# A change to a kernel

A Trainium2 kernel in raw Bass. Each change is traced through the code before it is run; then its result is given, and at the end why.

## The inputs

From the reference program:

~~~python
D_MODEL = 2048
BATCH = 1
SEQ = 256
DEPTH = 1
RET_HEADS = 4
RET_QK_DIM = 64
RET_V_DIM = 128
RET_WIDTH = RET_HEADS * RET_V_DIM
RET_CHUNK = 128
RET_COLS = 2 * RET_HEADS * RET_QK_DIM + 2 * RET_WIDTH
RWKV_HEADS = 8
RWKV_HEAD_DIM = 64
RWKV_WIDTH = RWKV_HEADS * RWKV_HEAD_DIM
RWKV_DECAY_RANK = 96
RWKV_A_RANK = 96
RWKV_GATE_RANK = 256
RWKV_GN_EPS = 64e-5
RWKV_COLS = 3 * RWKV_WIDTH + RWKV_DECAY_RANK + RWKV_A_RANK + RWKV_GATE_RANK
MOBA_HEADS = 8
MOBA_HEAD_DIM = 128
MOBA_WIDTH = MOBA_HEADS * MOBA_HEAD_DIM
MOBA_BLOCK = 256
MOBA_TOPK = 3
MOBA_Q_CHUNK = 32
MOBA_COLS = 3 * MOBA_WIDTH
NEG_INF = -1e30
MIX_WIDTH = RET_WIDTH + RWKV_WIDTH + MOBA_WIDTH
IN_COLS = RET_COLS + RWKV_COLS + MOBA_COLS
D_FF = 5632
CONV_WIDTH = 3
NORM_EPS = 1e-6
D_MIX = D_MODEL
D_FOURIER = D_MIX // 2
N_FOURIER_GROUPS = 4
FOURIER_GROUP = D_FOURIER // N_FOURIER_GROUPS
D_MLSTM = D_MIX - D_FOURIER
N_MLSTM_HEADS = 4
HEAD_V = D_MLSTM // N_MLSTM_HEADS
HEAD_QK = HEAD_V // 2
def setup_inputs(seed=0):
    out = dict(first_inputs(seed))
    for name, value in second_inputs(seed + 1).items():
        if name != "x":
            out[name + "_2"] = value
    return out
def setup_inputs(seed=0):
    import zlib
    import numpy as np
    out = dict(_drawn_inputs(seed))
    spreads = {}
    factors = {'rwkv_w_up': 8.0,
     'rwkv_a0': 8.0,
     'rwkv_k_k': 8.0,
     'rwkv_k_a': 8.0,
     'rwkv_ln_w': 8.0,
     'rwkv_ln_b': 8.0,
     'ffn_conv_b': 8.0,
     'norm_mix': 3.687,
     'norm_ffn': 3.528,
     'norm1_w_2': 8.0,
     'mlstm_norm_w_2': 28.191,
     'norm2_w_2': 8.0,
     'b_conv_2': 8.0,
     'norm_f_w_2': 7.708}
    for name, (base, spread) in spreads.items():
        noise = np.random.default_rng([zlib.crc32(name.encode()), seed]).standard_normal(out[name].shape)
        drawn = base * np.exp(spread * noise) if base else spread * noise
        out[name] = __import__('jax').numpy.asarray(drawn.astype(out[name].dtype))
    for name, factor in factors.items():
        out[name] = (out[name] * factor).astype(out[name].dtype)
    return out
~~~

## The kernel

This version passes the check below. Parts that the changes do not touch are left out, as marked.

~~~python
from contextlib import ExitStack, contextmanager
import numpy as np
import concourse.bass as bass
from concourse import mybir
F32 = mybir.dt.float32
F32R = mybir.dt.float32r
ALU = mybir.AluOpType
ACT = mybir.ActivationFunctionType
AX_X = mybir.AxisListType.X
P = 128
S = 256
D = 2048
KT = D // P
DFF = 5632
NFF = DFF // 512
SLAB = 1024
RING = 4
GS = KT // 2
EPS = 1e-6
EXP_HALF = float(np.exp(-0.5))
G_RR, G_RK, G_RV, G_LORA, G_TQK, G_TV, G_TG, G_MQ0, G_MK0, G_MV0, G_MQ1, G_MK1, G_MV1 = range(13)
MIX1 = 13
MIX2 = 8
B1_OUT = MIX1 * GS
B1_UP = B1_OUT + 4 * GS
B1_DOWN = B1_UP + 2 * NFF * GS
DOWN_HALF = NFF * 4
B2 = B1_DOWN + 2 * DOWN_HALF
B2_OUT = B2 + MIX2 * GS
B2_UP = B2_OUT + 4 * GS
# ... lines 31 to 45 left out
                  ("mfwd", 256), ("mbwd", 256), ("tri", 128), ("dft", 1024)]:
    TABS[_name] = (_at, _n)
    _at += _n
NTABS = _at
# ... lines 50 to 59 stand in the diff
def by_pe(u):
    return u < MIX_UNITS1[1] or MIX_UNITS2[0] <= u < MIX_UNITS2[1]
def ada_places(n0, units, spots):
    at = {}
    for u, spot in zip(range(*units), spots):
# ... lines 65 to 75 left out
def tables():
    t = np.zeros((P, NTABS), np.float32)
    def put(name, a):
        at, n = TABS[name]
        t[:, at:at + n] = np.asarray(a, np.float64).reshape(P, n)
    i = np.arange(P)
    row, col = i[:, None], i[None, :]
# ... lines 83 to 109 left out
        self.n, self.i, self.per, self.last = {}, None, {}, None
    def up(self, sem):
        self.n[sem] = self.n.get(sem, 0) + 1
        v = self.n[sem]
        self.last = (sem, v if self.i is None else v + self.per.get(sem, 0) * self.i)
        return sem, 1
    @contextmanager
    def loop(self, eng, count, per):
        before = dict(self.n)
# ... lines 119 to 121 left out
        for sem in set(self.n) | set(per):
# ... lines 123 to 125 left out
        self.i, self.per, self.last = None, {}, None
class Semaphores:
    def __init__(self, nc, ctx):
        def new(name):
            return ctx.enter_context(nc.semaphore(name))
# ... lines 131 to 133 left out
        self.step = new("step")
        self.a_act = new("a_act")
        self.a_done = new("a_done")
        self.acc_ready = new("acc_ready")
        self.ada_sum = new("ada_sum")
        self.ada_rows = new("ada_rows")
        self.sums_taken = new("sums_taken")
        self.psum_zero = new("psum_zero")
        self.ada_used = new("ada_used")
# ... lines 143 to 181 left out
        self.h_hi = new("h_hi")
        self.h_out = new("h_out")
        self.h_ready = new("h_ready")
# ... lines 185 to 191 left out
        self.kept = new("kept")
# ... lines 193 to 207 left out
        self.mix_split = new("mix_split")
# ... lines 209 to 217 left out
        self.ms_ready = new("ms_ready")
# ... lines 219 to 238 left out
        self.rw_mixed = new("rw_mixed")
        self.rw_out = new("rw_out")
        self.rw_self = new("rw_self")
# ... lines 242 to 246 left out
        self.slab_used = new("slab_used")
# ... lines 248 to 252 left out
        self.tabs_landed = new("tabs_landed")
# ... lines 254 to 258 left out
        self.u_ready = new("u_ready")
# ... lines 260 to 274 left out
def build(nc, wstream, adastream, x_in, cols_in, conv_in, tabs_in, rw_in, wg_in, out):
    ctx = ExitStack()
    with ctx:
        sem = Semaphores(nc, ctx)
# ... lines 279 to 293 left out
        hhi, _ = sb("hhi", [P, KT, S], F32R)
        hlo, _ = sb("hlo", [P, KT, S], F32R)
        ada_raw, _ = sb("ada_raw", [P, 2, 2048])
        acc, _ = sb("acc", [P, 2, 2, 256])
        cols, _ = sb("cols", [P, NCOLS])
        conv, _ = sb("conv", [P, 2, NFF, 32])
        modc, _ = sb("modc", [P, 192])
        cact, _ = sb("cact", [P, 32])
        tabs, _ = sb("tabs", [P, N_KEPT])
        colA, _ = sb("colA", [P, 16])
        mu1, _ = sb("mu1", [P, 20])
        cw, _ = sb("cw", [P, 32])
        small, _ = sb("small", [P, 256])
        rstd, _ = sb("rstd", [P, S])
# ... lines 308 to 310 left out
        xT, _ = sb("xT", [P, KT, S])
# ... lines 312 to 314 left out
        psum = ctx.enter_context(nc.psum_tensor("psum", [P, 8, 512], F32))
        bank = [psum[:, b, :] for b in range(8)]
# ... lines 317 to 319 left out
        def col(name, i, n=1):
            return cols[:, COLS[name] + i:COLS[name] + i + n]
        ident, ones, blk64 = tab("ident"), tab("ones"), tab("blk64")
# ... lines 323 to 328 left out
        def tiles(i):
            return page(i).rearrange("p (a s) -> p a s", s=S)
        def halves(i):
            return page(i).rearrange("p (a s) -> p a s", s=512)
        sums_at = 256
        ffn_sums = bank[7][:, 508:510]
        def start_place(k, s):
# ... lines 336 to 341 stand in the diff
        def flat(p):
            return psum[:, 2 * p:2 * p + 2, :].rearrange("p b s -> p (b s)")
        block = ctx.enter_context(nc.Block())
        def quarter(pg, h):
# ... lines 346 to 360 left out
        MIXED1 = [13, 15, 14, 2]
        def rows(h):
            return slice(64 * h, 64 * h + 64)
        def pe_mix1(pe, st, mm, part, spot):
# ... lines 365 to 385 stand in the diff
            pe.wait_ge(sem.lora_act, 1)
            for j in range(4):
                ins = mm(pair(2)[:, j, :], page(21)[:, j * P:(j + 1) * P], lo[:, 0, :], j % 2 == 0, True)
                if j == 3:
# ... lines 390 to 436 left out
            for t in range(4):
                def scores_of(src, banks, signal):
                    for h in range(2):
                        for kind, right in enumerate((4, 0)):
                            for b in range(2):
                                tok = slice(b * P, (b + 1) * P)
# ... lines 443 to 602 left out
            def moba_values(n):
                v = halves(MOBA[n][2])
                pe.wait_ge(sem.mo_pt, 4 * n + 4)
                pe.wait_ge(sem.kept, 6 + 3 * n)
# ... lines 607 to 623 left out
            fill(4)
            moba_values(1)
        def act_mix1(act, copy, fn, his):
            def kept(g, dst, f=ACT.Copy, scale=1.0):
# ... lines 628 to 639 stand in the diff
            fn(tiles(3)[:, 0, :], tiles(3)[:, 0, :], ACT.Tanh).then_inc(sem.lora_act, 1)
            fn(halves(3)[:, 1, :], halves(3)[:, 1, :], ACT.Sigmoid).then_inc(sem.lora_act, 1)
            act.wait_ge(sem.z_done, 1)
            for j in range(4):
                ins = fn(tiles(4)[:, j, :], pair(2)[:, j, :], ACT.Sigmoid, bias=col("w0", j))
# ... lines 645 to 654 left out
            fn(page(8), page(7), ACT.Exp).then_inc(sem.decays, 1)
            fn(page(9), page(7), ACT.Exp, scale=-1.0).then_inc(sem.decays, 1)
            act.wait_ge(sem.clx, 1)
            fn(page(4), page(4), ACT.Exp).then_inc(sem.decays, 1)
            his(G_TQK * GS + 8, G_TQK * GS + 9)
            act.wait_ge(sem.g_done, 1)
            copy(page(6), flat(2)).then_inc(sem.g_act, 1)
# ... lines 662 to 729 left out
            def moba_out(n):
                act.wait_ge(sem.mo_values, n + 1)
                copy(page(MOBA[n][3]), flat(2)).then_inc(sem.mo_out, 1)
# ... lines 733 to 749 left out
            for k, pg in enumerate(MIXED1):
                act.wait_ge(*((sem.ret_out, 1), (sem.rw_out, 1), (sem.mo_out, 1), (sem.mo_out, 2))[k])
                copy(hhi[:, 4 * k:4 * k + 4, :], tiles(pg)).then_inc(sem.mix_hi, 1)
        def dve_mix1(dve, at, st, tt, ts, stt, unit_rows):
# ... lines 754 to 767 stand in the diff
            for j in range(4):
                ts(tiles(10)[:, j, :], tiles(1)[:, j, :], col("k_k", j), None, ALU.mult).then_inc(*at.up(sem.kk0 if j == 3 else sem.step))
            dve.wait_ge(*one)
            V.memset(page(12).rearrange("p (c s) -> p c s", s=64)[:, :, 0:1], 0.0).then_inc(*at.up(sem.step))
            dve.wait_ge(sem.z_act, 1)
            ts(page(4), page(4), -EXP_HALF, None, ALU.mult).then_inc(*at.up(sem.step))
            dve.wait_ge(*at.last)
            V.tensor_tensor_scan(page(7), page(12), page(4), 0.0, ALU.mult, ALU.add).then_inc(*at.up(sem.cl))
            dve.wait_ge(*at.last)
            tt(page(4), page(7), page(4), ALU.subtract).then_inc(*at.up(sem.clx))
            unit_rows()
            dve.wait_ge(sem.a_act, 1)
            for j in range(4):
                ts(tiles(12)[:, j, :], tiles(5)[:, j, :], col("k_a", j), mu1[:, 16 + j:17 + j], ALU.mult, ALU.add).then_inc(*at.up(sem.step))
# ... lines 782 to 786 left out
            for j in range(4):
                ts(tiles(13)[:, j, :], tiles(13)[:, j, :], col("r_k", j), None, ALU.mult).then_inc(*at.up(sem.rk_ready if j == 3 else sem.step))
            dve.wait_ge(sem.kk_sum, 1)
            ts(page(11), flat(2), 1e-24, None, ALU.max).then_inc(*at.up(sem.kk_ms))
# ... lines 791 to 931 left out
            for k, pg in enumerate(MIXED1):
                dve.wait_ge(sem.mix_hi, k + 1)
                tt(hlo[:, 4 * k:4 * k + 4, :], tiles(pg), hhi[:, 4 * k:4 * k + 4, :].bitcast(F32),
                   ALU.subtract).then_inc(*at.up(sem.mix_split))
# ... lines 936 to 952 left out
        PARTS = ((pf0, 0, slice(0, S), 0), (pf1, 1, slice(P, S), 0), (pb1, 1, slice(0, S), 1), (pb0, 0, slice(0, P), 1))
        inv = page(22)[:, 0:512]
        floor_ = page(22)[:, 512:1024]
        hsq, hrms = page(13)[:, 0:512], page(13)[:, 512:768]
        mask_f, mask_b = page(20)[:, S:2 * S], page(20)[:, 0:S]
# ... lines 958 to 964 stand in the diff
                if g and (s == 3 or s == 1 and g < 7):
                    spot()
            def head_scores(h):
                if h == 0:
                    pe.wait_ge(sem.kept, kept2("k"))
# ... lines 970 to 1005 left out
                pe.wait_ge(sem.kept, kept2(("u0", "u1")[n // 2]))
# ... lines 1007 to 1085 left out
        def act_mix2(act, copy, fn, his):
            def kept(name):
                g = ORDER2.index(name)
                act.wait_ge(sem.slab_used, B2 + (g + 1) * GS)
                f, scale = (ACT.Sigmoid, 1.0) if name[0] == "g" else (ACT.Copy, P ** -0.5 if name == "q" else 1.0)
# ... lines 1091 to 1163 left out
        def dve_mix2(dve, at, st, tt, ts, stt, unit_rows):
            V = nc.vector
# ... lines 1166 to 1259 left out
                dve.wait_ge(sem.kept, kept2(("g0", "g1")[n]))
# ... lines 1261 to 1268 left out
        def _(sp):
            st = {"unit": 0}
            def slab(n, per=0, i=0):
                if n >= RING:
                    by_dve, v = lo_signal(n - RING)
                    sp.wait_ge(sem.lo2_ready if by_dve else sem.lo_ready, v + lo_per(n - RING, per) * i)
                sp.dma_start(raw[:, n % RING, :],
                             wstream[bass.ds(n + per * i, 1), :, :].rearrange("a p n -> (a p) n")
                             ).then_inc(sem.w_landed[n % RING], 16)
# ... lines 1278 to 1287 left out
            def mixer(n0, n1, first, units, spots):
                at = ada_places(first, units, spots)
                for n in range(n0, n1):
                    for u, s in at.get(n, ()):
                        assert u == st["unit"]
                        ada(s)
                    slab(n)
            def groups(n0, count, units, size=GS):
# ... lines 1296 to 1302 left out
                if count > 1:
                    u0 = st["unit"]
                    with sp.Fori(0, count - 1) as i:
                        body(n0 + size, i, size)
                    st["unit"] = u0 + per_turn * (count - 1)
            def down(n0, units):
                for half in range(2):
                    n = n0 + half * DOWN_HALF
# ... lines 1311 to 1345 stand in the diff
                             ).then_inc(sem.x_landed, 16)
            mixer(B1_OUT + GS, B1_UP, 0, MIX_UNITS1, SPOTS1)
            groups(B1_UP, NFF, {3: 0, 6: 1, GS + 3: 0, GS + 6: 1}, 2 * GS)
            down(B1_DOWN, True)
            for n in range(RING):
                slab(B2 + n)
            sp.wait_ge(sem.slab_used, B2)
            a, n = TABS["dft"]
            sp.dma_start(page(19), tabs_in[:, a:a + n]).then_inc(sem.tables2_landed, 16)
            a = TABS["mfwd"][0]
            sp.dma_start(page(20)[:, 0:640], tabs_in[:, a:a + 640]).then_inc(sem.tables2_landed, 16)
            sp.dma_start(small[:], wg_in).then_inc(sem.tables2_landed, 16)
# ... lines 1358 to 1361 left out
            for k in range(4):
                sp.wait_ge(sem.y_ready, k + 1)
                sp.dma_start(out[:, 4 * k:4 * k + 4, :], xT[:, 4 * k:4 * k + 4, :]
                             ).then_inc(sem.out_landed, 16)
            sp.wait_ge(sem.out_landed, 64)
# ... lines 1367 to 1377 left out
        def _(act):
            def copy(out_, in_, scale=1.0):
                return nc.scalar.activation(out_, in_, ACT.Copy, scale=scale)
            def fn(out_, in_, f, **kw):
                return nc.scalar.activation(out_, in_, f, **kw)
# ... lines 1383 to 1391 left out
            def his(n0, n1):
                for n in range(max(n0, next_hi[0]), n1):
                    hi(n)
                next_hi[0] = max(n1, next_hi[0])
# ... lines 1396 to 1403 left out
            def square2(k):
# ... lines 1405 to 1408 left out
                for j in range(4):
                    ins = fn(tiles(11 + k % 2)[:, j, :], xT[:, 4 * k + j, :], ACT.Square,
                             scale=col("norm_final", 4 * k + j))
# ... lines 1412 to 1421 left out
            def norm(N, hN=None, squared=0, n0=0):
                if N:
                    root(N, squared)
                if hN is not None:
                    for k in range(4):
                        act.wait_ge(sem.u_ready, 4 * hN + k + 1)
                        copy(hhi[:, 4 * k:4 * k + 4, :], tiles(13 + k % 2)).then_inc(sem.h_hi, 1)
                        if k:
                            his(n0 + 2 + k, n0 + 3 + k)
            def output(n0, N, hN):
                for g in range(4):
                    his(n0 + g * GS + 3, n0 + (g + 1) * GS + 3)
                    if g > 0:
                        square(N, g - 1)
                norm(N, hN, 3, n0 + 4 * GS)
# ... lines 1437 to 1442 left out
            def ffn(n0, b):
                gb = NFF * b
                more = 2 * GS
                def turn(t, i=None):
                    n1 = n0 + more * t
                    step = 0 if i is None else i
                    for half in range(2):
# ... lines 1450 to 1462 left out
                        for j in range(4):
                            c = 16 * half + 4 * j
                            ins = fn(tiles(11 + half)[:, j, :], u[:, j, :], ACT.Identity,
                                     scale=cw[:, c:c + 1], bias=cw[:, c + 3:c + 4])
# ... lines 1467 to 1479 left out
            def down(n0, b, more):
                def gs(kk):
                    gs_hi(n0, b, kk)
                for half in range(2):
# ... lines 1484 to 1487 left out
                    with act.Fori(0, 4) as i:
                        for s in range(2):
                            kk = kk0 + 2 + s
                            act.wait_ge(sem.slab_used, n0 + 4 * (kk - 1) + 8 * i)
                            if half == 0:
                                act.wait_ge(sem.g_made, NFF * b + kk + 1 + 2 * i)
                            copy(gshi[:, kk % 2, :, :], gT[:, bass.ds(4 * (kk % NFF) + 8 * i, 4), :]).then_inc(sem.gs_hi, 1)
# ... lines 1495 to 1502 left out
                    for kk in (kk0 + 9, kk0 + 10):
                        if kk + 1 < 2 * NFF:
                            gs(kk + 1)
                        his(n0 + 4 * kk + 3, n0 + 4 * kk + 7)
# ... lines 1507 to 1523 stand in the diff
        @block.tensor
        def _(pe):
            st = {"free": {0: None, 1: None}, "finished": 0}
            def mm(o, lhsT, rhs, start, stop=True):
                return nc.tensor.matmul(o, lhsT, rhs, start=start, stop=stop, skip_group_check=True)
# ... lines 1529 to 1535 left out
            def slab(n, p, rh, rl, first, last, per=0, i=0, kks=(0, 1)):
                ready(n, per, i)
                q = n % RING
                for kk in kks:
                    for j in range(4):
                        w = slice(kk * 512 + j * P, kk * 512 + (j + 1) * P)
                        ins = product(pair(p)[:, j, :], whi[:, q, w], wlo[:, q, w], rh[:, kk, :], rl[:, kk, :],
                                      first and kk == 0 and j % 2 == 0, last and kk == 1)
                        if kk == 1 and j == 3:
                            ins.then_inc(sem.slab_used, 1)
            def slab_tok(n, p, k, first, last, kks=(0, 1)):
                ready(n)
                q = n % RING
                for kk in kks:
                    w = slice(kk * 512, (kk + 1) * 512)
                    for tb in range(2):
# ... lines 1552 to 1556 left out
                        if kk == 1 and tb == 1:
                            ins.then_inc(sem.slab_used, 1)
            def finish(b=0, per=0, i=0):
                pe.wait_ge(sem.acc_ready, st["finished"] + 1 + per * i)
                st["finished"] += 1
                for j in range(2):
                    ins = mm(ffn_sums[:, j:j + 1], acc[:, b, 0, j * P:(j + 1) * P], ones[:, 0:1], j == 0)
                    if j:
                        ins.then_inc(sem.ada_sum, 1)
            def finish_rows(u, b=0):
# ... lines 1567 to 1573 stand in the diff
            def ada_half(u, s, place, rows):
                for k in range(8):
                    kt = 8 * s + k
                    g = 32 * (kt % 4)
                    c = (16 if u >= 48 else 0) + kt
                    ins = mm(rows[g:g + 1, 0:256], cact[:, c:c + 1], place[:, k * 256:(k + 1) * 256], kt < 4, kt >= 12)
                    if k == 7:
                        ins.then_inc((sem.ada_used, sem.ada_rows)[s], 1)
            def spot():
                u, (u0, u1), spots = st["unit"], st["units"], st["spots"]
                assert u == u1 or st["slabs"] == spots[u - u0], (u, st["slabs"])
                if u in st["after_taken"]:
                    pe.wait_ge(sem.sums_taken, st["after_taken"][u])
                if u > u0:
                    finish_rows(u - 1)
                if u == u1:
                    return
                for s in range(2):
                    pe.wait_ge(sem.ada_landed[s], 16 * (u - START_UNITS + 1))
                    ada_half(u, s, ada_raw[:, s, :], bank[7])
                st["unit"] += 1
            def part(n0, p, k0, k1, form=None, h_at=None, kks=(0, 1)):
                if k0 == 0 and kks[0] == 0 and st["free"][p]:
                    pe.wait_ge(*st["free"][p])
                for k in range(k0, k1):
                    if h_at and k % 2 == 0:
                        pe.wait_ge(h_at[0], h_at[1] + k // 2 + 1)
                    if form == "tok":
                        slab_tok(n0 + k, p, k, k == 0, k == GS - 1, kks)
                    else:
                        slab(n0 + k, p, hhi[:, 2 * k:2 * k + 2, :], hlo[:, 2 * k:2 * k + 2, :],
                             k == 0, k == GS - 1, kks=kks)
# ... lines 1606 to 1612 stand in the diff
            def sums2(k):
                for n in range(2):
                    pe.wait_ge(sem.sq_ready, 8 + 2 * k + n + 1)
                    for j in range(4):
                        ins = mm(bank[6][:, n * S:(n + 1) * S], ones, tiles((13, 11)[n] + k % 2)[:, j, :],
# ... lines 1618 to 1629 stand in the diff
                    spot()
                sums(N, 2)
                sums(N, 3)
            def up(n0, b, h0, segments):
                done = 0
                gb = NFF * b
                def body(t, i, per, units):
                    for half in range(2):
                        p = 1 - half
                        free = (sem.free_val, sem.free_gate)[half]
                        if i is None and t == 0:
                            pe.wait_ge(*st["free"][p])
                        else:
                            pe.wait_ge(free, gb + t + (0 if i is None else i))
                        for k in range(GS):
                            if i is None and t == 0 and half == 0 and k % 2 == 0:
                                pe.wait_ge(sem.h_ready, h0 + k // 2 + 1)
                            slab(n0 + 2 * GS * t + half * GS + k, p, hhi[:, 2 * k:2 * k + 2, :],
                                 hlo[:, 2 * k:2 * k + 2, :], k == 0, k == GS - 1, 2 * GS * per, 0 if i is None else i)
                        if half < units:
                            finish(0, units * per, 0 if i is None else i)
                for turns, units in segments:
                    if done == 0:
                        body(0, None, 0, units)
                        done, turns = 1, turns - 1
                    before = st["finished"]
                    with pe.Fori(0, turns) as i:
                        body(done, i, 1, units)
                    st["finished"] = before + units * turns
                    done += turns
            def down(n0, b, N, x0, units):
# ... lines 1661 to 1665 left out
                for half in range(2):
                    pa, pb = ((1, 0), (2, 1))[half]
                    kk0 = NFF * half
                    def chunk(kk, per=0, i=0, first=False, last=False):
                        pe.wait_ge(sem.gs_lo, 2 * NFF * b + kk + 1 + (per // 4) * i)
                        for g, p in enumerate((pa, pb)):
                            if first and half == 0:
                                pe.wait_ge((sem.free_gate, sem.free_val)[p], NFF * (b + 1))
                            if first and half == 1 and p == 1:
                                pe.wait_ge(sem.x_ready, x0 + 1)
# ... lines 1676 to 1692 left out
                    chunk(kk0 + 10, last=True)
                    if units:
                        finish()
                    if half == 1:
# ... lines 1697 to 1726 stand in the diff
            at = Count()
            V = nc.vector
            st = {"unit": 0}
            def tt(o, a, b, op_):
                return V.tensor_tensor(o, a, b, op_)
            def ts(o, a, s1, s2, op0, op1=ALU.bypass):
                if s2 is None:
                    return V.tensor_scalar(o, a, s1, None, op0)
                return V.tensor_scalar(o, a, s1, s2, op0, op1)
            def stt(o, a, s, b, op0, op1):
                return V.scalar_tensor_tensor(out=o, in0=a, scalar=s, in1=b, op0=op0, op1=op1)
            def modulation(u, static=True, per=0, i=0):
                dve.wait_ge(sem.ada_sum, u + 1 + per * i)
                s = bass.ds(2 * u + 2 * per * i, 2) if per else slice(2 * u, 2 * u + 2)
                b = bass.ds(COLS["bada"] + 2 * u + 2 * per * i, 2) if per else \
                    slice(COLS["bada"] + 2 * u, COLS["bada"] + 2 * u + 2)
                tt(modc[:, s], ffn_sums, cols[:, b], ALU.add).then_inc(*at.up(sem.step))
            def rows(u, b=0):
# ... lines 1745 to 1751 stand in the diff
                   col("bada", 2 * u0, 2 * (u1 - u0)), ALU.add).then_inc(*at.up(sem.sums_taken))
            def products(kts, src, base, buf, c0, used_at=None):
                marks = st["marks"]
                for kt in kts:
                    w = src[:, (kt - base) * 256:(kt - base + 1) * 256]
                    o = acc[:, buf, kt % 2, :]
                    c = cact[:, c0 + kt:c0 + kt + 1]
                    signal = sem.ada_used if kt == used_at else sem.step
                    if kt < 2:
                        ts(o, w, c, None, ALU.mult).then_inc(*at.up(signal))
                    else:
                        dve.wait_ge(*marks[kt % 2])
                        stt(o, w, c, o, ALU.mult, ALU.add).then_inc(*at.up(signal))
                    marks[kt % 2] = at.last
            def merge(buf):
                dve.wait_ge(*at.last)
                tt(acc[:, buf, 0, :], acc[:, buf, 0, :], acc[:, buf, 1, :], ALU.add).then_inc(*at.up(sem.acc_ready))
            def chunk(s, buf, u, per=0, i=0):
                dve.wait_ge(sem.ada_landed[s], 16 * (u - START_UNITS + 1) + 16 * per * i)
# ... lines 1771 to 1774 left out
            def unit(buf=0):
# ... lines 1776 to 1781 left out
            def unit_rows():
                u = st["spot"]
                st["spot"] += 1
                if u > st["unit"]:
# ... lines 1786 to 1792 stand in the diff
            def norm2():
                dve.wait_ge(sem.sq_used, 16)
                ts(rstd[:], bank[6][:, 0:S], 1.0 / D, EPS, ALU.mult, ALU.add).then_inc(*at.up(sem.ms_ready))
                dve.wait_ge(sem.sd_ready, 3)
                V.reciprocal(rstd[:], rstd[:]).then_inc(*at.up(sem.step))
                dve.wait_ge(*at.last)
                tt(rstd2, rstd[:], rstd[:], ALU.mult).then_inc(*at.up(sem.step))
# ... lines 1800 to 1802 left out
                ts(rstd2, rstd2, 1.0 / D, EPS, ALU.mult, ALU.add).then_inc(*at.up(sem.ms_ready))
                dve.wait_ge(sem.sd_ready, 4)
                V.reciprocal(rstd2, rstd2).then_inc(*at.up(sem.step))
                dve.wait_ge(*at.last)
                tt(rstd2, rstd2, rstd[:], ALU.mult).then_inc(*at.up(sem.step))
            def rstd4(r=None):
                return (rstd[:] if r is None else r).unsqueeze(1).broadcast_to([P, 4, S])
            def modulated(N, hN, gain, u0, up_at=None):
                shift, scale = u0, u0 + 16
                stt(colA[:], modc[:, scale:scale + 16], 1.0, col(gain, 0, 16), ALU.add, ALU.mult).then_inc(*at.up(sem.step))
# ... lines 1813 to 1819 left out
                split = []
# ... lines 1821 to 1862 left out
            def gs_lo(b, kk, per=0, i=0):
                kc = kk % NFF
                dve.wait_ge(sem.gs_hi, 2 * NFF * b + kk + 1 + per * i)
                src = gT[:, 4 * kc:4 * kc + 4, :] if not per else gT[:, bass.ds(4 * kc + 8 * i, 4), :]
                tt(gslo[:, kk % 2, :, :], src, gshi[:, kk % 2, :, :].bitcast(F32), ALU.subtract).then_inc(*at.up(sem.gs_lo))
            def ffn(n0, b, segments):
                done = 0
                for turns, units, own in segments:
                    u0 = st["unit"]
# ... lines 1872 to 1920 left out
            def down(n0, b, gate, x0, units, own):
                def gs(kk, per=0, i=0):
                    gs_lo(b, kk, per, i)
                for half in range(2):
# ... lines 1925 to 1932 left out
                    u0 = st["unit"]
# ... lines 1934 to 1953 left out
                    if units:
                        unit()
                    if half == 0:
                        gs(kk0 + 11)
                    los2 = min(n0 + 4 * (kk0 + 10) + 7, n0 + 8 * NFF)
# ... lines 1959 to 1979 stand in the diff
                    taken(16, 24)
                    dve.wait_ge(*at.last)
                    dve.wait_ge(sem.x_landed, 128)
                residual(B1_OUT + (g + 1) * GS, (MIX1 + g) % 2, g, 32)
            los(B1_UP, B1_UP + 3)
            dve.wait_ge(sem.ada_sum, MIX_UNITS1[1])
# ... lines 1986 to 1996 stand in the diff
            dve.wait_ge(sem.ada_sum, st["unit"])
            u = st["unit"] - 1
            tt(modc[:, 2 * u:2 * u + 2], ffn_sums, col("bada", 2 * u, 2), ALU.add).then_inc(*at.up(sem.sums_taken))
            dve_mix2(dve, at, st, tt, ts, stt, unit_rows)
            for g in range(4):
                unit_rows()
                residual(B2_OUT + (g + 1) * GS, (MIX2 + g) % 2, g, 96 + 32)
            los(B2_UP, B2_UP + 3)
            dve.wait_ge(sem.ada_sum, MIX_UNITS2[1])
# ... lines 2006 to 2012 stand in the diff
            down(B2_DOWN, 1, 96 + 80, 16, 0, 0)
            dve.wait_ge(*at.last)
            norm(5)
            scaled("norm_f", sem.y_ready)
def _slabs(w):
    k, n = w.shape
    return w.reshape(k // 256, 2, P, n // 512, 512).transpose(3, 0, 2, 1, 4).reshape(-1, P, SLAB)
def _down_slabs(w):
    return w.reshape(NFF, 2, 2, P, 2, 2, 512).transpose(4, 0, 5, 1, 3, 2, 6).reshape(-1, P, SLAB)
def _value_first(a):
    return np.concatenate([a[..., DFF:], a[..., :DFF]], -1)
def _up_slabs(w):
    v, g = _slabs(w[:, :DFF]), _slabs(w[:, DFF:])
    return np.concatenate([v.reshape(NFF, GS, P, SLAB), g.reshape(NFF, GS, P, SLAB)], 1).reshape(-1, P, SLAB)
# ... lines 2027 to 2034 left out
def lay_out(inp):
    g = {k: np.asarray(v) for k, v in inp.items()}
    w = g["w_in"][0]
    ret, rw, mo = w[:, :1536], w[:, 1536:3520], w[:, 3520:]
# ... lines 2039 to 2049 stand in the diff
    mu = g["rwkv_mu"][0]
    mu = np.concatenate([mu[:1536], _padded_lora(mu[1536:], 0)])
    cols = np.concatenate([_columns(v) for v in (
        g["c"], g["c_2"], g["b_ada"], g["b_ada_2"], g["norm_mix"], g["norm_ffn"], g["norm_final"], g["norm1_w_2"],
        g["norm2_w_2"], g["norm_f_w_2"], mu, g["rwkv_w0"], g["rwkv_a0"], g["rwkv_k_k"], g["rwkv_k_a"],
        g["rwkv_r_k"], g["rwkv_ln_w"], g["rwkv_ln_b"], g["mlstm_norm_w_2"])]
        + [np.broadcast_to(g["b_gates_2"][None, gate_order], (P, 16))], 1)
    def conv(cw, cb, order):
        rows = np.stack([cw[order[0]], cw[order[1]], cw[order[2]], cb])
# ... lines 2059 to 2081 left out
~~~

## The check

Each version is built for the chip and then run in the instruction-level simulator with its race detector on. The run must end, and the outputs must be finite and agree with the reference within bounds. A version can fail by a data race, a semaphore race, a deadlock, NaN or inf, wrong values, a read of memory that it has not written, or a refusal by the build. The simulator fills memory that was never written with NaN and refuses most reads of bytes that still belong to an earlier tile. The race detector takes semaphore waits and drains, with what follows from them, as order. Queue order serves between TensorE's matmuls and transposes, except in the row-tile case below; on another engine it does not order a compute instruction's write after an earlier compute instruction's read, whatever the distance. It also counts as data races, when nothing orders them, two engines on one PSUM bank and 32-partition quadrant, reads included; two matmuls from different row tiles of one tiling mode into one bank and quadrant; and two Pool instructions in which different Q7 cores both read or both write the same 16 partitions, the cores being counted from each operand's start partition. A wait on an engine's compute instruction covers its earlier compute instructions. Most reads of SBUF or PSUM bytes last written under another tensor's name are refused, padding included.

## Change 1, to the kernel above

~~~diff
--- before.py
+++ after.py
@@ -50,10 +50,17 @@
 N_KEPT = TABS["id64"][0] + TABS["id64"][1]
 START_UNITS = 16
 START_PAIRS = 4
-SPOTS1 = (16, 24, 32, 36, 40, 44, 48, 52, 56, 60, 64, 68, 72, 75, 78, 80, 83, 86, 93, 98, 100, 112, 120, 128)
+SPOTS1 = (32, 36, 40, 44, 48, 52, 56, 60, 64, 68, 72, 75, 78, 80, 83, 86, 93, 98, 100, 112, 116, 120, 124, 128)
 SPOTS2 = (12, 16, 20, 24, 28, 32, 36, 40, 44, 48, 52, 56, 64, 72, 80, 88)
 MIX_UNITS1 = (START_UNITS, START_UNITS + len(SPOTS1))
 MIX_UNITS2 = (72, 72 + len(SPOTS2))
+TOGETHER = [(g, i) for i in range(GS) for g in ((0, 1, 2) if i < GS - 1 else (1, 0, 2))]
+LEAVING = (1, 0, 2, 3)
+LEFT_AT = [TOGETHER.index((g, GS - 1)) + 1 for g in LEAVING[:3]] + [4 * GS]
+def start_unit_id(u):
+    return u // 2 + START_UNITS // 2 * (u % 2)
+def pair_of(g):
+    return (0, 1, 2, 1)[g] if g < 4 else g % 2
 def rows_made(u):
     assert u < MIX_UNITS1[1] or MIX_UNITS2[0] <= u < MIX_UNITS2[1], u
     return u + 1 if u < MIX_UNITS1[1] else MIX_UNITS1[1] + u + 1 - MIX_UNITS2[0]
@@ -336,6 +343,8 @@
             if k == 0:
                 return ada_raw[:, s, :]
             return arena[:, 4 * k - 4 + 2 * s:4 * k - 2 + 2 * s, :].rearrange("p a n -> p (a n)")
+        def start_u(i):
+            return tiles(13 + i % 2)[:, 0:2, :]
         rstd2 = page(12)[:, 0:S]
         def pair(p):
             return psum[:, 2 * p:2 * p + 2, :].rearrange("p b (h s) -> p (b h) s", s=S)
@@ -365,21 +374,20 @@
             def group(g, k0=0, k1=GS, kks=(0, 1)):
                 assert st["slabs"] == g * GS + k0, (st["slabs"], g, k0)
                 st["slabs"] = g * GS + k1 if kks[-1] == 1 else g * GS + k0
-                part(g * GS, g % 2, k0, k1, "tok" if g in (G_TV, G_MV0, G_MV1) else None,
-                     (sem.h_ready, 0) if g == 0 else None, kks)
+                part(g * GS, pair_of(g), k0, k1, "tok" if g in (G_TV, G_MV0, G_MV1) else None, None, kks)
                 if k1 == GS and kks[-1] == 1:
-                    st["free"][g % 2] = (sem.rw_mixed, g + 1) if g < 4 else (sem.kept, g - 3)
+                    st["free"][pair_of(g)] = (sem.rw_mixed, 4) if g < 4 else (sem.kept, g - 3)
             halves_done = [0]
             def fill(n):
                 for _ in range(n):
                     g, k = divmod(halves_done[0], 2 * GS)
                     group(G_TV + g, k // 2, k // 2 + 1, (k % 2,))
                     halves_done[0] += 1
-            for g in range(4):
-                group(g, 0, 4)
-                group(g, 4, 8)
-                if g:
-                    spot()
+            for e, g in enumerate(LEAVING[:3]):
+                st["free"][pair_of(g)] = (sem.rw_mixed, e + 1)
+            group(G_LORA, 0, 4)
+            group(G_LORA, 4, 8)
+            spot()
             pe.wait_ge(sem.tables1_landed, 64)
             lo = tiles(3)
             group(G_TQK, 0, 2)
@@ -628,12 +636,12 @@
                 act.wait_ge(sem.slab_used, (g + 1) * GS)
                 nc.scalar.activation(page(dst), flat(g % 2), f, scale=scale).then_inc(sem.kept, 1)
             act.wait_ge(sem.mu1_ready, 1)
-            for g in range(4):
-                his(g * GS + 3, (g + 1) * GS + 3)
-                act.wait_ge(sem.slab_used, (g + 1) * GS)
+            for e, g in enumerate(LEAVING):
+                his(0, LEFT_AT[e] + 3)
+                act.wait_ge(sem.slab_used, LEFT_AT[e])
                 for j in range(4):
                     c = 4 * g + j
-                    ins = fn(tiles(g)[:, j, :], pair(g % 2)[:, j, :], ACT.Identity, scale=mu1[:, c:c + 1])
+                    ins = fn(tiles(g)[:, j, :], pair(pair_of(g))[:, j, :], ACT.Identity, scale=mu1[:, c:c + 1])
                     if j == 3:
                         ins.then_inc(sem.rw_self, 1)
             act.wait_ge(sem.rw_mixed, 4)
@@ -754,14 +762,14 @@
             V = nc.vector
             ts(mu1[:, 0:16], col("mu", 0, 16), -1.0, 1.0, ALU.mult, ALU.add).then_inc(*at.up(sem.step))
             ts(mu1[:, 16:20], col("k_a", 0, 4), -1.0, 1.0, ALU.mult, ALU.add).then_inc(*at.up(sem.mu1_ready))
-            for g in range(4):
-                if g:
+            for e, g in enumerate(LEAVING):
+                if e == 3:
                     unit_rows()
-                dve.wait_ge(sem.rw_self, g + 1)
+                dve.wait_ge(sem.rw_self, e + 1)
                 for j in range(4):
                     c = 4 * g + j
                     t = tiles(g)[:, j, :]
-                    stt(t[:, 1:S], pair(g % 2)[:, j, 0:S - 1], col("mu", c), t[:, 1:S], ALU.mult, ALU.add).then_inc(*at.up(sem.rw_mixed if j == 3 else sem.step))
+                    stt(t[:, 1:S], pair(pair_of(g))[:, j, 0:S - 1], col("mu", c), t[:, 1:S], ALU.mult, ALU.add).then_inc(*at.up(sem.rw_mixed if j == 3 else sem.step))
             unit_rows()
             V.memset(page(12), 1.0).then_inc(*at.up(sem.step))
             one = at.last
@@ -958,7 +966,7 @@
         def pe_mix2(pe, st, mm, part, spot):
             def slot(g, s):
                 part(B2 + g * GS, g % 2, 2 * s, 2 * s + 2, "tok" if ORDER2[g][0] in "vu" else None,
-                     (sem.h_ready, 8) if g == 0 else None)
+                     (sem.h_ready, 12) if g == 0 else None)
                 if s == 3:
                     st["free"][g % 2] = (sem.kept, 10 + g)
                 st["slabs"] = GS * g + 2 * s + 2
@@ -1311,35 +1319,35 @@
                     for k in range(4):
                         slab(n + k)
                     groups(n + 4, 5, {1: 0, 4: 1} if units else {})
-            def start_unit(k, i=None):
-                for s in range(2):
-                    m = 2 * k + s
-                    if i is not None:
-                        sp.wait_ge((sem.ada_used, sem.ada_rows)[s], k + 1 + START_PAIRS * i)
-                        m = m + 2 * START_PAIRS * (i + 1)
-                    src = adastream[m:m + 1] if i is None else adastream[bass.ds(m, 1), :, :]
-                    sp.dma_start(start_place(k, s), src.rearrange("a p n -> (a p) n")
-                                 ).then_inc(sem.start_landed[2 * k + s], 16)
+            def start_units(u0, u1):
+                for u in range(u0, min(u1, START_UNITS)):
+                    k = u % START_PAIRS
+                    for s in range(2):
+                        m = 2 * start_unit_id(u) + s
+                        if u >= START_PAIRS:
+                            sp.wait_ge((sem.ada_used, sem.ada_rows)[s], u - START_PAIRS + 1)
+                        sp.dma_start(start_place(k, s), adastream[m:m + 1].rearrange("a p n -> (a p) n")
+                                     ).then_inc(sem.start_landed[2 * k + s], 16)
             sp.dma_start(cols[:], cols_in).then_inc(sem.cols_landed, 16)
-            start_unit(0)
-            sp.dma_start(tabs[:], tabs_in[:, 0:N_KEPT]).then_inc(sem.tabs_landed, 16)
-            for k in range(1, START_PAIRS):
-                start_unit(k)
             for k in range(4):
                 sp.dma_start(xT[:, 4 * k:4 * k + 4, :], x_in[:, 4 * k:4 * k + 4, :]).then_inc(sem.x_landed, 16)
-            with sp.Fori(0, START_UNITS // START_PAIRS - 1) as i:
-                for k in range(START_PAIRS):
-                    start_unit(k, i)
-            st["unit"] = START_UNITS
+            sp.dma_start(tabs[:], tabs_in[:, 0:N_KEPT]).then_inc(sem.tabs_landed, 16)
+            start_units(0, 2)
             for n in range(RING):
                 slab(n)
+            start_units(2, 6)
+            for i in range(GS):
+                for n in range(3 * i + 4, min(3 * i + 7, 3 * GS)):
+                    slab(n)
+                start_units(2 * i + 6, 2 * i + 8)
+            st["unit"] = START_UNITS
             sp.dma_start(conv[:], conv_in).then_inc(sem.conv_landed, 16)
             for dst, name in ((page(19), "retdecay"), (page(20)[:, 0:S], "alibi")):
                 a, n = TABS[name]
                 sp.dma_start(dst, tabs_in[:, a:a + n]).then_inc(sem.tables1_landed, 16)
             sp.dma_start(page(21), rw_in[:, 0, :]).then_inc(sem.tables1_landed, 16)
             sp.dma_start(page(22), rw_in[:, 1, :]).then_inc(sem.tables1_landed, 16)
-            mixer(RING, B1_OUT + GS, 0, MIX_UNITS1, SPOTS1)
+            mixer(3 * GS, B1_OUT + GS, 0, MIX_UNITS1, SPOTS1)
             sp.wait_ge(sem.mix_split, 4)
             for k in range(4):
                 sp.dma_start(xT[:, 4 * k:4 * k + 4, :], x_in[:, 4 * k:4 * k + 4, :]
@@ -1507,17 +1515,20 @@
             act.wait_ge(sem.cols_landed, 16)
             fn(cact[:], col("c", 0, 32), ACT.Silu).then_inc(sem.cact_ready, 1)
             root(0)
-            his(0, 3)
-            norm(0, 0, 4)
+            his(0, 2)
+            for i in range(GS):
+                act.wait_ge(sem.u_ready, i + 1)
+                copy(hhi[:, 2 * i:2 * i + 2, :], start_u(i)).then_inc(sem.h_hi, 1)
+                his(3 * i + 2, 3 * i + 5)
             act_mix1(act, copy, fn, his)
-            output(B1_OUT, 1, 1)
+            output(B1_OUT, 1, 2)
             ffn(B1_UP, 0)
             down(B1_DOWN, 0, True)
             for k in (2, 3):
                 square2(k)
-            norm(2, 2, 4, B2)
+            norm(2, 3, 4, B2)
             act_mix2(act, copy, fn, his)
-            output(B2_OUT, 4, 3)
+            output(B2_OUT, 4, 4)
             ffn(B2_UP, 1)
             down(B2_DOWN, 1, False)
             norm(5, None, 2)
@@ -1567,7 +1578,7 @@
                 pe.wait_ge(sem.acc_ready, u + 1)
                 st["finished"] = u + 1
                 for j in range(2):
-                    c = sums_at + 2 * u + j
+                    c = sums_at + 2 * (start_unit_id(u) if u < START_UNITS else u) + j
                     ins = mm(bank[7][:, c:c + 1], acc[:, b, 0, j * P:(j + 1) * P], tab("sel")[:, 0:1], j == 0)
                     if j:
                         ins.then_inc(sem.ada_sum, 1)
@@ -1606,7 +1617,7 @@
             def sums(N, k):
                 pe.wait_ge(sem.sq_ready, 4 * N + k + 1)
                 for j in range(4):
-                    ins = mm(bank[6][:, 0:S], ones, tiles(13 + k % 2)[:, j, :], k == 0 and j == 0,
+                    ins = mm(bank[6 if N else 0][:, 0:S], ones, tiles(13 + k % 2)[:, j, :], k == 0 and j == 0,
                        k == 3 and j == 3)
                     if j == 3:
                         ins.then_inc(sem.sq_used, 1)
@@ -1618,12 +1629,15 @@
                                  k == 0 and j == 0 and n == 0, k == 3 and j == 3)
                         if j == 3:
                             ins.then_inc(sem.sq_used, 1)
-            def output(n0, g0, N, x0, h_at):
+            def output(n0, g0, N, x0, h_at, mid):
                 for g in range(4):
                     p = (g0 + g) % 2
                     part(n0 + g * GS, p, 0, 4, h_at=h_at if g == 0 else None)
                     if g >= 2:
                         sums(N, g - 2)
+                    if mid and g in (1, 2):
+                        st["slabs"] = (g0 + g) * GS + 4
+                        spot()
                     part(n0 + g * GS, p, 4, GS, h_at=h_at if g == 0 else None)
                     st["free"][p] = (sem.x_ready, x0 + g + 1)
                     st["slabs"] = (g0 + g + 1) * GS
@@ -1697,30 +1711,39 @@
                         for k in range(2, 4):
                             sums_of(k)
             pe.wait_ge(sem.tabs_landed, 16)
+            for n in range(4):
+                sums(0, n)
+            def start_pair(i):
+                for u in (2 * i, 2 * i + 1):
+                    for s in range(2):
+                        pe.wait_ge(sem.start_landed[2 * (u % START_PAIRS) + s], 16 * (u // START_PAIRS + 1))
+                        ada_half(u, s, start_place(u % START_PAIRS, s), bank[6 + u % 2])
+            def start_sums(i):
+                for u in (2 * i, 2 * i + 1):
+                    finish_rows(u, u % 2)
             pe.wait_ge(sem.cact_ready, 1)
             pe.wait_ge(sem.psum_zero, 1)
-            for u in range(START_UNITS):
-                turn, k = divmod(u, START_PAIRS)
-                if u >= 2:
-                    finish_rows(u - 2, u % 2)
-                for s in range(2):
-                    pe.wait_ge(sem.start_landed[2 * k + s], 16 * (turn + 1))
-                    ada_half(u, s, start_place(k, s), bank[4 + u % 2])
-                if u == START_PAIRS - 1:
-                    for n in range(4):
-                        sums(0, n)
-            for u in (START_UNITS - 2, START_UNITS - 1):
-                finish_rows(u, u % 2)
-            st.update(unit=MIX_UNITS1[0], units=MIX_UNITS1, spots=SPOTS1, slabs=0, after_taken={MIX_UNITS1[0]: 1, 37: 2})
+            start_pair(0)
+            start_sums(0)
+            for n, (g, i) in enumerate(TOGETHER):
+                if n % 3 == 0:
+                    if i + 1 < GS:
+                        pe.wait_ge(sem.sums_taken, i + 1)
+                        start_pair(i + 1)
+                    pe.wait_ge(sem.h_ready, i + 1)
+                if n % 3 == 1 and i + 1 < GS:
+                    start_sums(i + 1)
+                slab(n, pair_of(g), hhi[:, 2 * i:2 * i + 2, :], hlo[:, 2 * i:2 * i + 2, :], i == 0, i == GS - 1)
+            st.update(unit=MIX_UNITS1[0], units=MIX_UNITS1, spots=SPOTS1, slabs=3 * GS, after_taken={MIX_UNITS1[0]: 8, 35: 9})
             pe_mix1(pe, st, mm, part, spot)
-            output(B1_OUT, MIX1, 1, 0, (sem.mix_split, 0))
-            up(B1_UP, 0, 4, [(NFF, 2)])
+            output(B1_OUT, MIX1, 1, 0, (sem.mix_split, 0), True)
+            up(B1_UP, 0, 8, [(NFF, 2)])
             down(B1_DOWN, 0, 2, 4, True)
             st["free"] = {0: (sem.x_ready, 8), 1: (sem.x_ready, 8)}
-            st.update(unit=MIX_UNITS2[0], units=MIX_UNITS2, spots=SPOTS2, slabs=0, after_taken={MIX_UNITS2[0]: 4})
+            st.update(unit=MIX_UNITS2[0], units=MIX_UNITS2, spots=SPOTS2, slabs=0, after_taken={MIX_UNITS2[0]: 11})
             pe_mix2(pe, st, mm, part, spot)
-            output(B2_OUT, MIX2, 4, 12, (sem.mix_split, 4))
-            up(B2_UP, 1, 12, [(8, 1), (3, 0)])
+            output(B2_OUT, MIX2, 4, 12, (sem.mix_split, 4), False)
+            up(B2_UP, 1, 16, [(8, 1), (3, 0)])
             down(B2_DOWN, 1, 5, 16, False)
         @block.vector
         def _(dve):
@@ -1745,7 +1768,7 @@
                 dve.wait_ge(sem.ada_rows, rows_made(u))
                 if u > 1:
                     dve.wait_ge(sem.ada_sum, u - (u < START_UNITS))
-                V.tensor_copy(acc[:, b, 0, :], bank[4 + u % 2 if u < START_UNITS else 7][:, 0:256]
+                V.tensor_copy(acc[:, b, 0, :], bank[6 + u % 2 if u < START_UNITS else 7][:, 0:256]
                               ).then_inc(*at.up(sem.acc_ready))
             def taken(u0, u1):
                 tt(modc[:, 2 * u0:2 * u1], bank[7][:, sums_at + 2 * u0:sums_at + 2 * u1],
@@ -1786,7 +1809,7 @@
                     rows(u - 1)
             def norm(N):
                 dve.wait_ge(sem.sq_used, 4 * (N + 1))
-                ts(rstd[:], bank[6][:, 0:S], 1.0 / D, EPS, ALU.mult, ALU.add).then_inc(*at.up(sem.ms_ready))
+                ts(rstd[:], bank[6 if N else 0][:, 0:S], 1.0 / D, EPS, ALU.mult, ALU.add).then_inc(*at.up(sem.ms_ready))
                 dve.wait_ge(sem.sd_ready, N + 1)
                 V.reciprocal(rstd[:], rstd[:]).then_inc(*at.up(sem.step))
                 dve.wait_ge(*at.last)
@@ -1959,21 +1982,41 @@
                     los(n0 + 4 * (kk0 + 10) + 3, los2)
                 for k, p in enumerate((2, 1)):
                     residual(n0 + 8 * NFF, p, 2 + k, gate)
-            V.memset(psum[:, 4:6, :], 0.0).then_inc(*at.up(sem.step))
+            V.memset(bank[6][:, 0:256], 0.0).then_inc(*at.up(sem.step))
             V.memset(bank[7], 0.0).then_inc(*at.up(sem.psum_zero))
             dve.wait_ge(*at.last)
             dve.wait_ge(sem.cols_landed, 16)
-            for u in range(START_UNITS):
-                rows(u, u % 2)
-                if u == 2 * START_PAIRS:
-                    norm(0)
-            dve.wait_ge(sem.ada_sum, START_UNITS)
-            taken(0, START_UNITS)
-            dve.wait_ge(*at.last)
+            norm(0)
+            split = []
+            for i in range(GS):
+                two = slice(2 * i, 2 * i + 2)
+                scale = slice(16 + 2 * i, 16 + 2 * i + 2)
+                for u in (2 * i, 2 * i + 1):
+                    rows(u, u % 2)
+                u = start_u(i)
+                if i >= 2:
+                    dve.wait_ge(*split[i - 2])
+                tt(u, xT[:, two, :], rstd[:].unsqueeze(1).broadcast_to([P, 2, S]), ALU.mult).then_inc(*at.up(sem.step))
+                dve.wait_ge(sem.ada_sum, 2 * i + 2)
+                tt(modc[:, two], bank[7][:, sums_at + 2 * i:sums_at + 2 * i + 2], col("bada", 2 * i, 2),
+                   ALU.add).then_inc(*at.up(sem.step))
+                tt(modc[:, scale], bank[7][:, sums_at + 16 + 2 * i:sums_at + 16 + 2 * i + 2], col("bada", 16 + 2 * i, 2),
+                   ALU.add).then_inc(*at.up(sem.sums_taken))
+                dve.wait_ge(*at.last)
+                stt(colA[:, two], modc[:, scale], 1.0, col("norm_mix", 2 * i, 2), ALU.add, ALU.mult).then_inc(*at.up(sem.step))
+                dve.wait_ge(*at.last)
+                for j in range(2):
+                    c = 2 * i + j
+                    ts(u[:, j, :], u[:, j, :], colA[:, c:c + 1], modc[:, c:c + 1],
+                       ALU.mult, ALU.add).then_inc(*at.up(sem.u_ready if j else sem.step))
+                dve.wait_ge(sem.h_hi, i + 1)
+                tt(hlo[:, two, :], u, hhi[:, two, :].bitcast(F32), ALU.subtract).then_inc(*at.up(sem.h_ready))
+                split.append(at.last)
             st.update(unit=MIX_UNITS1[0], spot=MIX_UNITS1[0])
-            modulated(0, 0, "norm_mix", 0)
             dve_mix1(dve, at, st, tt, ts, stt, unit_rows)
             for g in range(4):
+                if g in (1, 2):
+                    unit_rows()
                 unit_rows()
                 if g == 0:
                     dve.wait_ge(sem.ada_sum, 24)
@@ -1986,11 +2029,11 @@
             taken(24, MIX_UNITS1[1])
             dve.wait_ge(*at.last)
             st["unit"] = at.n[sem.ada_used] = MIX_UNITS1[1]
-            modulated(1, 1, "norm_ffn", 48, B1_UP)
+            modulated(1, 2, "norm_ffn", 48, B1_UP)
             ffn(B1_UP, 0, [(1, 2, 45), (3, 2, 46), (NFF - 5, 2, 46), (1, 2, 46)])
             down(B1_DOWN, 0, 80, 4, 1, 16)
             dve.wait_ge(*at.last)
-            modulated(2, 2, "norm1", 96)
+            modulated(2, 3, "norm1", 96)
             dve.wait_ge(*at.last)
             scaled("norm_final", sem.x_ready)
             st["spot"] = st["unit"]
@@ -2006,7 +2049,7 @@
             taken(*MIX_UNITS2)
             dve.wait_ge(*at.last)
             st["unit"] = at.n[sem.ada_used] = MIX_UNITS2[1]
-            modulated(4, 3, "norm2", 96 + 48, B2_UP)
+            modulated(4, 4, "norm2", 96 + 48, B2_UP)
             ffn(B2_UP, 1, [(1, 1, 29), (7, 1, 30), (NFF - 9, 0, 14), (1, 0, 14)])
             modulation(st["unit"] - 1)
             dve.wait_ge(*at.last)
@@ -2039,11 +2082,12 @@
     lora = _padded_lora(rw[:, 1536:], 1)
     w1 = np.concatenate([rw[:, :1536], lora, ret] + [mo[:, 1024 * c + 512 * h:1024 * c + 512 * h + 512]
                                                      for h in range(2) for c in range(3)], 1)
+    s1 = _slabs(w1)
     w2 = g["w_in_2"]
     in2 = np.concatenate([w2[:, a:a + 512] for a in (1024, 1536, 2048, 0, 2560, 512, 3072, 3584)], 1)
     gate_order = [4 * k + h for k in (0, 2, 1, 3) for h in range(4)]
     wstream = np.concatenate([
-        _slabs(w1), _slabs(g["w_out"][0]), _up_slabs(g["w_ffn_up"][0]), _down_slabs(g["w_ffn_down"][0]),
+        s1[[GS * g + i for g, i in TOGETHER]], s1[3 * GS:], _slabs(g["w_out"][0]), _up_slabs(g["w_ffn_up"][0]), _down_slabs(g["w_ffn_down"][0]),
         _slabs(in2), _slabs(g["w_out_2"]), _up_slabs(_value_first(g["w_up_2"])), _down_slabs(g["w_down_2"])])
     assert wstream.shape[0] == N_SLABS
     ada = np.concatenate([_ada(g["w_ada"][0]), _ada(g["w_ada_2"])])
~~~

### Trace

1. Hunks in order.
- Constants: `SPOTS1` shifted, still 24 entries; new `TOGETHER`, `LEAVING`, `LEFT_AT`, `start_unit_id`, `pair_of`.
- `start_u`: views of pages 13 and 14.
- `pe_mix1`: groups 0 to 2 leave it; pairs 0, 1, 2, 1; only one early spot.
- `act_mix1`/`dve_mix1`: groups leave in the order 1, 0, 2, 3.
- `pe_mix2`: `h_ready` base 8 becomes 12.
- SP: start units unrolled and interleaved with slabs 0 to 23.
- ACT: hi parts of h in eight pieces; norm numbers raised by one.
- `finish_rows`: the sum column is permuted for start units.
- `sums`/`norm`: bank 0 when N is 0. `output`: spots in mid group.
- PE start: pairs of units in banks 6 and 7, interleaved with 24 slabs.
- DVE `rows`: banks 6 and 7 instead of 4 and 5; new loop of eight turns.
- Host: slabs reordered by `TOGETHER`.

2. Spot arithmetic. Does the assertion `st["slabs"] == spots[u - u0]` hold at the changed places? After group 3 slabs is 32, which is `SPOTS1[0]`, for unit 16. In the output, units 35 to 39 stand at 112, 116, 120, 124, 128: after g=0, mid g=1, after g=1, mid g=2, after g=2. These match `(g0 + g) * GS + 4` for 13+1 and 13+2. The end of g=3 would be 136, and whether a spot follows it is settled by left-out lines. DVE loses three `unit_rows()` before groups 1 to 3, keeps one at e == 3, and gains two at g in (1, 2). PE loses three spots and keeps the one after LORA, with two gained. The balance is equal on both sides.

3. Counts of `sums_taken`. The start loop raises it once per turn, eight in all, so unit 16 waits for 8. `taken(16, 24)` makes 9, and unit 35 waits for 9. `taken(24, 40)` makes 10, and the single-unit add before mix2 makes 11, as `after_taken={MIX_UNITS2[0]: 11}` asks. `u_ready` and `h_ready` rise by eight in the start, so the next norm uses number 2 (4*2 = 8), and `up` uses base 8, mix2 base 12, the last `up` base 16. These agree.

4. Bank 0. Sums of squares go to `bank[0]`, and `norm(0)` reads it on VectorE. Can slab 0 write bank 0 while that read is in flight? Before slab 0 PE does `pe.wait_ge(sem.h_ready, i + 1)` with i=0, and `h_ready` comes from VectorE after `norm(0)`. Ordered.

5. Pairs. Groups 0, 1, 2 open pairs 0, 1, 2, banks 0 to 5; start units sit in 6 and 7. LORA reuses pair 1 after `(sem.rw_mixed, 1)`, which is group 1's shift, first in `LEAVING`. `LEFT_AT` starts 22, 23, 24: the last three entries of `TOGETHER` are groups 1, 0, 2. At e=0 ACT reads pair 1 after 22 slabs, while the remaining slabs write pairs 0 and 2. No shared bank.

6. `start_u` pages. Turn 0 writes page 13, last read as squares by PE; VectorE has passed `sq_used` 4. Turn 2 rewrites it after `dve.wait_ge(*split[0])` and after `h_hi` 1, so ACT's copy is complete. Ordered.

7. Slab feed. ACT does `his(0, 2)`, then after turn i's copy `his(3 * i + 2, 3 * i + 5)`. At i=0 this covers slabs 2 to 4; slab 4 reuses a ring slot, freed by slab 0, which needs `h_ready` 1, which needs only the `h_hi` already issued. At i=1, slabs 5 to 7 need earlier slabs, and slabs 3 to 5 need `h_ready` 2, whose `h_hi` precedes them. No cycle. The lo parts are made in left-out lines.

8. Next-pair handover. Turn i reads `bank[7][:, sums_at + ...]` after `ada_sum` 2i+2, and the second read raises `sums_taken` to i+1. PE waits for i+1 before `start_pair(i + 1)` writes bank 7 again. A wait on the second read covers the first. Ordered, for i=0, 3 and 6 alike; the last pair, 7, has no successor until unit 16, which waits for 8.

9. Within a pair: units 2i (bank 6) and 2i+1 (bank 7). PE issues both `ada_half` pairs, then `start_sums(i)`, that is `finish_rows(2i, 0)` and `finish_rows(2i+1, 1)`. `finish_rows` writes `bank[7][:, c:c + 1]` with c from 256 upward. VectorE runs `rows(2i)` on bank 6, then `rows(2i+1)`, which copies `bank[7][:, 0:256]`.
Question: is the copy of bank 7 ordered with the write by `finish_rows(2i)`? The columns differ, but the Trainium skill's PSUM page says that two engines collide by bank and quadrant, whichever columns they touch.

10. i=0. `finish_rows(0)` waits `pe.wait_ge(sem.acc_ready, u + 1)`, 1, raised by `rows(0)`. `rows(1)` waits `ada_rows` 2; `if u > 1` skips its other wait. So once `rows(0)` and `start_pair(0)` end, PE may start the matmul into bank 7 while VectorE starts the copy out of bank 7. `finish_rows(0)` does not need `acc_ready` 2, and `rows(1)` does not need `ada_sum` 1. Nothing orders them in either direction.

11. Middle trip, i=3: `rows(7)` waits `ada_rows` 8 and `ada_sum` 7 - 1 = 6; `finish_rows(6)` waits `acc_ready` 7 and yields `ada_sum` 7. Unordered again. One slab stands between on PE, but it carries no wait on the copy. Last trip, i=7: `rows(15)` waits `ada_sum` 14, `finish_rows(14)` waits `acc_ready` 15. The same gap.

12. Could another wait cover it? Both functions appear whole in the diff's context. Between `rows(2i)` and `rows(2i+1)` VectorE has nothing else. For u of 16 and above the term `(u < START_UNITS)` is 0, so the copy waits for `ada_sum` u, the sums of unit u - 1; the relaxed wait suited the old banks 4 and 5, which shared nothing with the sums in bank 7. Both accesses cover all 128 partitions, so the quadrants coincide. `rows(2i)` in bank 6 meets no such write.

13. Forecast. Arithmetic, handover, slab feed and semaphore bases close. The fault is step 10: in the first pair the VectorE read of bank 7 by `rows(1)` and the TensorE write of bank 7 by `finish_rows(0)` have no order, and once `rows(0)` and `start_pair(0)` are done both can start, so overlap is also likely in time. It recurs in all eight turns and is met before the first slab. The race detector should report a PSUM bank conflict.

Verdict before the run: it fails with a data race (chance of passing: 5 in 100).

### Result

The version failed with a data race.

~~~text
PsumBankConflict: PSUM bank conflict (core 0): DVE READ(psum) and the earlier PE WRITE(psum) both use PSUM bank 7, partitions 0-31, and nothing orders them: the earlier instruction is PE instruction #50 and engine DVE is only synchronized with PE instructions through #48.
Prior Instruction I-4215 :  PE Matmult out=[dt.float32@psum_set+3841:[[4096, 128], [1, 1]]] in=[dt.float32@tabs_60_set+1408:[[1476, 128], [1, 1]], dt.float32@acc_55_set+128:[[1024, 128], [1, 128]]] start_tensor_calc=False stop_tensor_calc=True tile_size=(128, 128) tile_position=(0, 0)  update:S[ada_sum]++1
Current Instruction I-16097 : DVE TensorCopy wait:S[ada_rows]>=2 out=[dt.float32@acc_55_set+512:[[1024, 128], [1, 256]]] in=[dt.float32@psum_set+3584:[[4096, 128], [1, 256]]]  update:S[acc_ready]++1
~~~

## Trying a fix

Step 10 found this. The prior write, PE #50 at psum+3841 (bank 7, column 257, `ada_sum`++), is the second matmul of `finish_rows(0)`. The DVE TensorCopy waiting for `ada_rows`>=2 at psum+3584 is `rows(1)`. Odd start copies must wait for `ada_sum` u; even ones use bank 6.

~~~diff
--- before.py
+++ after.py
@@ -1767,6 +1767,6 @@
             def rows(u, b=0):
                 dve.wait_ge(sem.ada_rows, rows_made(u))
-                if u > 1:
-                    dve.wait_ge(sem.ada_sum, u - (u < START_UNITS))
+                if u:
+                    dve.wait_ge(sem.ada_sum, u - (u < START_UNITS and u % 2 == 0))
                 V.tensor_copy(acc[:, b, 0, :], bank[6 + u % 2 if u < START_UNITS else 7][:, 0:256]
                               ).then_inc(*at.up(sem.acc_ready))
~~~

`rows(2i+1)` now waits for `ada_sum` 2i+1, raised by `finish_rows(2i)`, which needs only `acc_ready` 2i+1 from the earlier `rows(2i)`. That closes no cycle, and `finish_rows(2i+1)` still follows the copy through `acc_ready` 2i+2. Even units keep their old wait and units from 16 on are unchanged. The first fault stopped the run early, so a second one may hide in the moved spots or in left-out slab feeding. Chance of passing: 82 in 100.

The patched version passed the check.

The run confirms the cure: each odd start copy now follows the preceding sum write. It was not run on a chip. "Odd start copies must wait" is too strong, since holding the sums until both copies end would also order them. "Needs only `acc_ready` 2i+1" is false: `finish_rows(2i)` also queues behind `start_pair(i)` and, from i=1 on, behind one slab. The printed waits of these rest on loads and earlier turns; the slab's lo part is made in left-out lines, and there the passing run shows that no cycle closes.

## Why change 1 failed

The rule comes from the check and the Trainium skill's PSUM page: two engines collide per bank and quadrant, whatever the columns. Before the change the start units accumulated in banks 4 and 5, away from the sums in bank 7, so the looser wait was harmless. That page measured the chip's result as `PSUM_COLLISION` with wrong data on overlap, so a chip is at risk too (not run).

The trace in hindsight. The forecast was right, and steps 9 and 10 decided it. Step 2 errs twice, without effect on the verdict. It said that left-out lines settle whether a spot follows g=3, but the `spot()` that closes each turn of `output` is printed; after g=3 `u == u1`, so it only finishes unit 39. It also miscounted: of three early `unit_rows()` and three early spots, two of each go and one of each stays, and the two gained restore the balance. The recounts in steps 3, 5 and 11 hold: `sums_taken` 8, 9, 10 and 11; `LEFT_AT` starting 22, 23, 24; `ada_sum` 6 and 14. The pass of the patched version agrees with the closings in steps 2 to 8; of these, step 7 rested on left-out lines for the lo parts. Its "needs only the `h_hi` already issued" is also too narrow: `h_ready` 1 comes after VectorE's waits for `ada_rows` 2 and `ada_sum` 2 as well, which PE meets before slab 0.

To carry over. When accumulators move into a PSUM bank that also holds other columns in use, recheck every wait that was loose because the banks were apart, and order the two engines by bank and quadrant, not by column.
